# A change to a kernel

A Trainium2 kernel in raw Bass. Each change is traced through the code before it is run; then its result is given, and at the end why.

## The inputs

From the reference program:

~~~python
D_MODEL = 1024
BATCH = 1
SEQ = 512
DEPTH = 1
N_META = 16
BLOCK = 128
PAD = BLOCK - N_META
WINDOW = 128
A_HEADS = 8
A_KV_HEADS = 2
A_HEAD_DIM = 64
B_HEADS = 8
B_HEAD_DIM = 64
B_Q_RANK = 256
B_KV_RANK = 128
IDX_HEADS = 4
IDX_DIM = 64
TOPK_MAX = 256
N_BUCKETS = 32
MAX_DISTANCE = 128
TOTAL_HEADS = A_HEADS + B_HEADS
D_FF = -(-8 * D_MODEL // (3 * 256)) * 256
EPS = 1e-6
NEG = -1e30
IN_WIDTHS = (A_HEADS * A_HEAD_DIM, A_KV_HEADS * A_HEAD_DIM, A_KV_HEADS * A_HEAD_DIM,
             B_Q_RANK, B_KV_RANK, IDX_HEADS * IDX_DIM, IDX_DIM, IDX_HEADS, 2 * D_MODEL)
IN_SPLITS = tuple(sum(IN_WIDTHS[:i + 1]) for i in range(len(IN_WIDTHS) - 1))
D_IN = sum(IN_WIDTHS)
HEAD_DIM = 64
A_HEADS_2 = D_MODEL // 256
A_V_DIM = 2 * HEAD_DIM
A_WIDTH = A_HEADS_2 * A_V_DIM
B_HEADS_2 = D_MODEL // 128
B_KV_HEADS = max(1, B_HEADS_2 // 4)
B_GROUP = B_HEADS_2 // B_KV_HEADS
B_WIDTH = B_HEADS_2 * HEAD_DIM
D_FF_2 = -(-8 * D_MODEL // (3 * 256)) * 256
VA_W = A_WIDTH
def setup_inputs(seed=0):
    out = dict(first_inputs(seed))
    for name, value in second_inputs(seed + 1).items():
        if name != "x":
            out[name + "_2"] = value
    return out
def setup_inputs(seed=0):
    import zlib
    import numpy as np
    out = dict(_drawn_inputs(seed))
    spreads = {}
    factors = {'b_gates': 8.0,
     'q_norm_g': 8.0,
     'kv_norm_g': 4.826,
     'idx_k_ln_g': 3.27,
     'idx_k_ln_b': 5.704,
     'sinks': 8.0,
     'norm_mix_2': 3.536,
     'lambda_q1_2': 8.0,
     'lambda_k1_2': 3.091,
     'subln_gain_2': 6.679,
     'sink_logits_2': 64.0,
     'norm_ffn_2': 4.061,
     'norm_final_2': 8.052,
     'lambda_q2_2': 8.0,
     'lambda_k2_2': 8.0}
    for name, (base, spread) in spreads.items():
        noise = np.random.default_rng([zlib.crc32(name.encode()), seed]).standard_normal(out[name].shape)
        drawn = base * np.exp(spread * noise) if base else spread * noise
        out[name] = jnp.asarray(drawn.astype(out[name].dtype))
    for name, factor in factors.items():
        out[name] = (out[name] * factor).astype(out[name].dtype)
    return out
~~~

## The kernel

This version passes the check below. Parts that the changes do not touch are left out, as marked.

~~~python
from contextlib import ExitStack
import numpy as np
import concourse.bass as bass
from concourse import mybir
F32 = mybir.dt.float32
F32R = mybir.dt.float32r
BF16 = mybir.dt.bfloat16
I32 = mybir.dt.int32
ACT = mybir.ActivationFunctionType
ALU = mybir.AluOpType
AX_X = mybir.AxisListType.X
P = 128
D = 1024
KD = D // P
SEQ = 512
NB = SEQ // P
META = 16
NKEY = META + SEQ
MC = NB
# ... lines 20 to 23 left out
HD = 64
NH = 8
# ... lines 26 to 30 left out
QSCALE = HD ** -0.5
LAMBDA0 = 0.8 - 0.6
RSQRT_SEED = float(0x5F3759DF)
NEAR = 2 * P
LEN_A = NEAR + P - 1
LEN_B = NKEY + P - 1
# ... lines 37 to 46 left out
    for length, far in ((LEN_A, P), (LEN_B, 1 << 20)):
# ... lines 48 to 59 left out
PHASES = [("kv1", 4, KD, 1), ("bq1", 2, KD, 1), ("iq1", 2, KD, 1), ("aq1", 4, KD, 2), ("uq1", 4, 2, 1),
# ... lines 61 to 66 left out
PAIRS = {n: s // 2 for n, s, _, _ in PHASES}
# ... lines 68 to 85 left out
class Tally:
    def __init__(self, eng, sem):
        self.eng, self.sem, self.n, self.off = eng, sem, 0, 0
    def link(self, ins):
        ins.then_inc(self.sem, 1)
        self.n += 1
        self.eng.wait_ge(self.sem, self.off + self.n)
# ... lines 93 to 124 left out
        for h in range(NH):
            yield i, h, lo, n * P, w, m, bias, [(lo + c, w + P * c) for c in range(n)]
def two_banks(ap, width):
# ... lines 128 to 138 stand in the diff
        def sem(name):
            return ctx.enter_context(nc.semaphore(name))
        base = -(-nc.sbuf_base // 32) * 32
        top = [base]
        size = {F32: 4, F32R: 4, BF16: 2, I32: 4}
        def at(name, shape, offset, dt=F32):
            n = int(np.prod(shape[1:])) * size[dt]
            assert offset + n <= nc.sbuf_usable_end, (name, offset + n - nc.sbuf_usable_end)
            return nc.alloc_sbuf_tensor_at(name, shape, dt, offset=offset), -(-(offset + n) // 32) * 32
        def keep(name, shape, dt=F32):
            tensor, top[0] = at(name, shape, top[0], dt)
            return tensor
        hT = keep("hT", [P, KD, SEQ])
        stage = keep("stage", [P, 2, NFH * P])
        wh = keep("wh", [P, 2, NFH * P], F32R)
        wl = keep("wl", [P, 2, NFH * P], F32R)
        Rk = keep("Rk", [P, NKEY])
# ... lines 156 to 162 stand in the diff
        g12 = keep("g12", [P, KD])
        kvg = keep("kvg", [P, P])
        ikg = keep("ikg", [P, 2, HD])
        sinkb = keep("sinkb", [P, 2, NH])
        nsink = keep("nsink", [P, 2, NH])
# ... lines 168 to 173 stand in the diff
        iwn = keep("iwn", [P, NB, 4])
        negm = keep("negm", [P, 2 * NB * NH])
        rsum = keep("rsum", [P, 2 * NB * NH])
        st = keep("st", [P, 12, NH])
# ... lines 178 to 192 left out
        hn = keep("hn", [P, 2, KD, NKEY], F32R)
# ... lines 194 to 206 left out
        aqT, o = at("aqT", [P, 4, SEQ], ar0)
        biasA, o = at("biasA", [P, NH, NEAR], o)
        kz, o = at("kz", [P, NH, NKEY], ar0)
        biasB, o = at("biasB", [P, NH, NKEY], o)
        akz, o = at("akz", [P, 2, NKEY], o)
        avn, o = at("avn", [P, NB + 1, P], o)
        cT, o = at("cT", [P, NKEY], o)
# ... lines 214 to 216 left out
        acc, o = at("acc", [P, NB, NKEY], o1)
# ... lines 218 to 223 left out
        bkvT, o = at("bkvT", [P, NKEY], o2)
        ikwT, o = at("ikwT", [P, NKEY], o)
        avT, o = at("avT", [P, NKEY], o)
# ... lines 227 to 233 stand in the diff
        o = max(o, o3)
        causal, o = at("causal", [P, NKEY], o)
        assert o4 <= o
        tail = o
        qT, o = at("qT", [P, 4, SEQ], tail)
        selm, _ = at("selm", [P, NB, NKEY], o, BF16)
        diag, o6 = at("diag", [P, NB, P], o)
        sq, o6 = at("sq", [P, SEQ], o6)
# ... lines 242 to 247 left out
        bqg, o7 = at("bqg", [P, 2, 2, SEQ], o7, F32R)
# ... lines 249 to 276 left out
        psS = ctx.enter_context(nc.psum_tensor("psS", [P, 4, 512], F32))
# ... lines 278 to 283 left out
        psT = ctx.enter_context(nc.psum_tensor("psT", [P, 2, 512], F32))
        def fin_bank(n, half):
            return psS[:, n, :] if half == 0 else (psL[:, 0, :], psL[:, 1, :], psT[:, 0, :], psS[:, 0, :])[n]
        fA_row = nc.dram_tensor("bias_row_A", [NH, LEN_A], F32).ap()
        fB_row = nc.dram_tensor("bias_row_B", [NH, LEN_B], F32).ap()
        fA_dram = nc.dram_tensor("bias_by_distance_A", [P, NH, LEN_A + 1], F32).ap()
        fB_dram = nc.dram_tensor("bias_by_distance_B", [P, NH, LEN_B + 1], F32).ap()
        w_in = [sem(f"w_in{b}") for b in range(2)]
        hi = [sem(f"hi{b}") for b in range(2)]
        lo = [sem(f"lo{b}") for b in range(2)]
        mm = [sem(f"mm{b}") for b in range(2)]
        ev = [sem(f"ev{b}") for b in range(2)]
        x_in = [sem(f"x_in{q}") for q in range(4)]
        dve_own = sem("dve_own")
        pool_own = sem("pool_own")
        meta_in, g1_in, rows_in, tab_in, vec_in, wuk_in, lam_in, lam_sum = [
# ... lines 300 to 306 stand in the diff
            sem(n) for n in "nat_t nat_taken nat_ok key_t key_taken bqhi bqlo".split()]
# ... lines 308 to 314 stand in the diff
            ph[n] = {k: sem(f"{n}_{k}") for k in "s neg p pt ptx pv meta es on".split()}
        oT_mm, o_hi, o_lo = [sem(n) for n in "oT_mm o_hi o_lo".split()]
        mix_ok, mix_hi, mix_lo, t_ok, hid_ok, hid_hi, hid_lo = [
            sem(n) for n in "mix_ok mix_hi mix_lo t_ok hid_ok hid_hi hid_lo".split()]
        h_sq, h_sq2, hg_hi, hg_lo = [sem(n) for n in "h_sq h_sq2 hg_hi hg_lo".split()]
        biasD_ok, biasW_ok, dist_ok, df_sum, y_sq, lam_e = [
            sem(n) for n in "biasD_ok biasW_ok dist_ok df_sum y_sq lam_e".split()]
        fin_gain, fin_rms, fin_out = sem("fin_gain"), sem("fin_rms"), sem("fin_out")
        fin_t, fin_ok = [sem("fin_t0"), sem("fin_t1")], [sem("fin_ok0"), sem("fin_ok1")]
# ... lines 324 to 329 left out
        def _(sp):
            def load(name, i, b, src, col, piece=0, width=P):
# ... lines 332 to 335 left out
                sp.dma_start(slot[:, :, piece:piece + width], src[:, :, bass.ds(col, width)]).then_inc(w_in[b], 16)
# ... lines 337 to 343 left out
            for name, n in ROWS[1:]:
                src = t[name].rearrange("a (k p) -> (a k) p", p=P) if len(t[name].shape) == 2 else t[name].rearrange("(k p) -> k p", p=P)
                sp.dma_start(rows[ROW[name]:ROW[name] + n, :], src).then_inc(rows_in, 16)
# ... lines 347 to 401 left out
        @block.gpsimd
        def _(pool):
            own = Tally(pool, pool_own)
# ... lines 405 to 411 stand in the diff
            own.link(pool.affine_select(out=mine8[:], in_=mine8[:], compare_op=ALU.is_ge, fill=0.0, base=META - 1,
                                        pattern=[[META, NH]], channel_multiplier=-1))
            own.link(pool.memset(tab[BUCKETS:BUCKETS + 1, :], NEG))
            own.link(pool.memset(Rk[:, 0:META], 1.0))
            pool.memset(ones[:], 1.0).then_inc(consts, 1)
            for l, name in enumerate(("sinks", "sink_logits_2")):
                src = t[name]
                pool.dma_start(sinkb[:, l, :], bass.AP(tensor=src.tensor, offset=0, ap=[[0, P], [1, NH]])).then_inc(vec_in, 16)
            pool.dma_start(kvg[:], bass.AP(tensor=t["kv_norm_g"].tensor, offset=0, ap=[[0, P], [1, P]])).then_inc(vec_in, 16)
            for n, name in enumerate(("idx_k_ln_g", "idx_k_ln_b")):
# ... lines 422 to 427 stand in the diff
            pool.affine_select(out=causal[:], in_=causal[:], compare_op=ALU.is_ge, fill=NEG, base=NKEY - P,
                               pattern=[[-1, NKEY]], channel_multiplier=1).then_inc(zeros, 1)
            def low(name, i, b):
                pool.wait_ge(hi[b], PAIR0[name] + i + 1)
                n = KC[name] * P
                pool.tensor_tensor(wl[:, b, 0:n], stage[:, b, 0:n], wh[:, b, 0:n].bitcast(F32), ALU.subtract).then_inc(lo[b], 1)
            def low_pair(name, i):
                low(name, i, 0)
                low(name, i, 1)
# ... lines 437 to 465 stand in the diff
                if j >= 3:
                    pool.wait_ge(ph["la"]["neg"], j - 2)
                pool.tensor_tensor(biasM[:, j % 3, 0:K], biasB[:, h, NKEY - K:NKEY], selm[:, i, 0:K], ALU.add).then_inc(biasM_ok, 1)
# ... lines 469 to 475 stand in the diff
            pool.wait_ge(ph["w1"]["neg"], NB * NH)
            for g in range(2):
                other = slice((1 - g) * HD, (2 - g) * HD)
                pool.memset(kz[other, :, :].rearrange("p (c g) k -> p c g k", g=2)[:, :, g, :], 0.0).then_inc(kz_zero, 1)
# ... lines 480 to 493 left out
            def bias_window(h0, h1):
                for h in range(h0, h1):
                    pool.tensor_scalar(biasW[:, h, META:META + WIN2], tmp[:, 0, 0:WIN2],
                                       -(2.0 ** -(h + 1.0)), None, ALU.mult).then_inc(biasW_ok, 1)
# ... lines 498 to 506 stand in the diff
            low_pair("qb2", 0)
            low_pair("qb2", 1)
            bias_block(0)
# ... lines 510 to 521 left out
        def _(act):
# ... lines 523 to 526 left out
            def high(name, i, b):
                act.wait_ge(w_in[b], 16 * (LOAD0[name] + LOADS[name]) + i * (16 * LOADS[name]))
                if not (name == "kv1" and isinstance(i, int) and i == 0):
                    act.wait_ge(mm[b], PAIR0[name] + i)
                n = KC[name] * P
                act.activation(wh[:, b, 0:n], stage[:, b, 0:n], ACT.Copy).then_inc(hi[b], 1)
            def high_next(name, i, last):
                if not last:
                    high(name, i + 1, 0)
                elif AFTER[name]:
                    high(AFTER[name], 0, 0)
            def only_high(name):
                if PAIRS[name] == 2:
                    high(name, 0, 1)
                    high_next(name, 0, False)
                elif PAIRS[name] > 2:
                    with act.Fori(0, PAIRS[name] - 1) as i:
                        high(name, i, 1)
                        high_next(name, i, False)
                high(name, PAIRS[name] - 1, 1)
                high_next(name, PAIRS[name] - 1, True)
            for k in range(KD):
# ... lines 549 to 553 left out
                act.activation(hT[:, k, :], x_bank(k), ACT.Copy).then_inc(x_taken, 1)
# ... lines 555 to 563 left out
            act.activation(hn[:, 0, :, 0:META], metaT[:, 0, :, :], ACT.Copy).then_inc(mhi, 1)
# ... lines 565 to 571 left out
                act.activation(junk[:], xin[:, n, :], ACT.Square, accum_out=st[:, 0, n:n + 1]).then_inc(x_sq, 1)
            high("kv1", 1, 0)
            act.wait_ge(lam_sum, 1)
# ... lines 575 to 602 stand in the diff
                        if step % 2 == 0:
                            high(f"gates{l}", step // 2, 1)
                        else:
                            high_next(f"gates{l}", step // 2, step == 2 * KD - 1)
# ... lines 607 to 620 left out
            def take_turn(p, n, width, dst):
# ... lines 622 to 624 left out
                act.activation(dst[:, n % 2, 0:width], psT[:, n % 2, 0:width], ACT.Copy).then_inc(p["ptx"], 1)
            def heads_high(m, dst, gain=1.0, before={}):
                for i in range(NB):
# ... lines 628 to 630 left out
                    act.activation(dst[:, 0, :, i * P:(i + 1) * P], psS[:, i, :].rearrange("p (c q) -> p c q", c=4),
                                   ACT.Copy, scale=gain).then_inc(o_hi, 1)
# ... lines 633 to 643 left out
            def odd_keys(c):
                act.wait_ge(kz_mm, c + 1)
                act.activation(as_halves(kz[HD:P, 2 * c + 1, :], NKEY), kz_banks(c)[HD:P, :, 0:NKEY // 2], ACT.Copy).then_inc(kz_odd, 1)
# ... lines 647 to 649 left out
            for c in (1, 3):
                act.wait_ge(vB_mm, c + 1)
                act.activation(vB[:, c, :], vB_bank(c), ACT.Copy).then_inc(vB_a, 1)
# ... lines 653 to 660 left out
            def branches(l):
                name, m0 = f"br{l}", (l - 1) * KD
                def pair(i, last):
# ... lines 664 to 667 left out
                    act.activation(mix[:, 0, bass.ds(i, 1), :], mix32[:, 2, :], ACT.Copy).then_inc(mix_hi, 1)
# ... lines 669 to 793 left out
        def _(v):
# ... lines 795 to 797 left out
            def low(name, i, b):
                if name in POOL_LOW:
                    return
                v.wait_ge(hi[b], PAIR0[name] + i + 1)
                n = KC[name] * P
                v.tensor_tensor(wl[:, b, 0:n], stage[:, b, 0:n], wh[:, b, 0:n].bitcast(F32), ALU.subtract).then_inc(lo[b], 1)
            def low_next(name, i, last):
                if not last:
                    low(name, i + 1, 0)
                elif AFTER[name]:
                    low(AFTER[name], 0, 0)
# ... lines 809 to 830 left out
            def x_low(k):
                g = ROW["attn_norm_g"] + k
                v.wait_ge(x_taken, k + 1)
                v.scalar_tensor_tensor(out=hn[:, 1, k, META:], in0=hT[:, k, :], scalar=gvec[:, g:g + 1],
                                       in1=hn[:, 0, k, META:].bitcast(F32), op0=ALU.mult, op1=ALU.subtract).then_inc(xlo, 1)
            v.wait_ge(gvec_t, 1)
            v.tensor_copy(gvec[:, 0:KD], psT[:, 1, 0:KD]).then_inc(gvec_ok, 1)
            v.wait_ge(gvec_ok, 1)
            def meta_low(count):
                v.wait_ge(mhi, count)
                v.tensor_tensor(hn[:, 1, :, 0:META], metaT[:, count - 1, :, :], hn[:, 0, :, 0:META].bitcast(F32), ALU.subtract).then_inc(mlo, 1)
# ... lines 842 to 853 left out
            v.tensor_copy(gvec[:, KD:], psT[:, 1, KD:NROWS]).then_inc(gvec_ok, 1)
# ... lines 855 to 878 left out
            v.wait_ge(consts, 1)
# ... lines 880 to 882 left out
            v.tensor_copy(R, psT[:, 1, :]).then_inc(R_ok, 1)
            v.wait_ge(R_ok, 1)
            def start_rest():
# ... lines 886 to 891 left out
                v.wait_ge(f_mm, 1)
                v.tensor_copy(fA[:], psL[0:NH, 0, 0:LEN_A]).then_inc(fA_ok, 1)
                v.wait_ge(f_mm, 2)
                v.tensor_copy(fB[:, 0:512], psL[0:NH, 1, :])
                v.tensor_copy(fB[:, 512:LEN_B], psT[0:NH, 0, 0:LEN_B - 512]).then_inc(fA_ok, 1)
# ... lines 897 to 899 left out
            def take_keys(name, i, b, dst):
                done(name, i, b)
                v.tensor_tensor(as_halves(dst, NKEY), psS[:, 2 * b:2 * b + 2, 0:NKEY // 2], as_halves(Rk[:], NKEY), ALU.mult).then_inc(ev[b], 1)
            def take_scaled(name, i, b, dst, by, scale=1.0):
                done(name, i, b)
                v.scalar_tensor_tensor(out=dst, in0=psL[:, b, :], scalar=scale, in1=by, op0=ALU.mult, op1=ALU.mult).then_inc(ev[b], 1)
            def split_keys(name, i, b, dst, again=0):
# ... lines 907 to 914 stand in the diff
                ins.then_inc(ev[b], 1)
            keys = [bkvT[:], ikwT[:], None, avT[:]]
            for i in range(2):
# ... lines 918 to 931 left out
            v.wait_ge(ev[0], PAIR0["bq1"] + 1)
            v.wait_ge(ev[1], PAIR0["bq1"] + 1)
            dv.link(v.tensor_tensor(sq[:], bqT[:, 0, :], bqT[:, 0, :], ALU.mult))
            dv.link(v.tensor_tensor(tmp[:, 0, :], bqT[:, 1, :], bqT[:, 1, :], ALU.mult))
            v.tensor_tensor(sq[:], sq[:], tmp[:, 0, :], ALU.add).then_inc(ssq_in, 1)
            v.wait_ge(zeros, 1)
            v.wait_ge(nat_t, 1)
            for n, dst in enumerate((cn, ikn, avn)):
                dv.link(v.tensor_copy(dst[:, 0:NB, :], psS[:, n, :].rearrange("p (c f) -> p c f", c=NB)))
# ... lines 941 to 952 stand in the diff
            dv.link(v.tensor_tensor(t5, cn[:], cn[:], ALU.mult))
            dv.link(v.tensor_reduce(st[:, 6, 0:NC], t5, AX_X, ALU.add))
            dv.link(v.tensor_scalar(st[:, 7, 0:NC], st[:, 6, 0:NC], 1.0 / P, EPS, ALU.mult, ALU.add))
            rsqrt(st[:, 7, 0:NC], rs[:, 0:NC], NC)
# ... lines 957 to 965 stand in the diff
            dv.link(v.tensor_reduce(st[:, 6, 0:NC], ik, AX_X, ALU.add))
            dv.link(v.tensor_scalar(st[:, 7, 0:NC], st[:, 6, 0:NC], 1.0 / HD, None, ALU.mult))
            dv.link(v.tensor_tensor(ikx[:], ik, spread(st[:, 7, 0:NC], HD), ALU.subtract))
            dv.link(v.tensor_tensor(t5, ikx[:], ikx[:], ALU.mult))
            dv.link(v.tensor_reduce(st[:, 6, 0:NC], t5, AX_X, ALU.add))
            dv.link(v.tensor_scalar(st[:, 7, 0:NC], st[:, 6, 0:NC], 1.0 / HD, EPS, ALU.mult, ALU.add))
            rsqrt(st[:, 7, 0:NC], rs[:, 0:NC], NC)
            dv.link(v.tensor_tensor(ikx[:], ikx[:], spread(rs[:, 0:NC], HD), ALU.mult))
            dv.link(v.tensor_tensor(ikx[:], ikx[:], ikg[:, 0, :].unsqueeze(1).broadcast_to([P, NC, HD]), ALU.mult))
# ... lines 975 to 1017 stand in the diff
                    if GATE_DONE[l][step] == j - 1:
                        name, (i, b) = f"gates{l}", divmod(step, 2)
# ... lines 1020 to 1022 left out
                        v.tensor_tensor(tmp[:, b, :], psL[:, b, :], R, ALU.mult).then_inc(ev[b], 1)
            best = st[:, 9, :]
            ROUNDS = TOPK // 8
            def top_rounds(j):
                blk, n = divmod(j, ROUNDS // 2)
                K = META + P * (blk + 1)
# ... lines 1029 to 1031 left out
                if n == ROUNDS // 2 - 1:
                    v.tensor_scalar(selm[:, blk, 0:K], acc[:, blk, 0:K], TAKEN / 2, NEG, ALU.is_gt, ALU.mult).then_inc(sel_ok, 1)
# ... lines 1034 to 1036 left out
            def sink_sum(p, l, i):
                v.wait_ge(p["neg"], NH * (i + 1))
                v.tensor_tensor(st[:, 2, :], sinkb[:, l, :], negm[:, i * NH:(i + 1) * NH], ALU.add).then_inc(p["es"], 1)
            def sink_normed(p, i, dst, turns):
# ... lines 1041 to 1044 left out
                v.tensor_tensor(dst[:, i, :].rearrange("p (h d) -> p h d", h=NH), psS[:, 2 * (i % 2) + 1, :].rearrange("p (h d) -> p h d", h=NH),
                                spread(st[:, 5, :], HD), ALU.mult).then_inc(p["on"], 1)
            def heads_low(m, dst, gain=1.0, before=None):
                for i in range(NB):
                    if before:
                        before(i)
                    v.wait_ge(o_hi, NB * m + i + 1)
                    c = slice(i * P, (i + 1) * P)
# ... lines 1053 to 1059 stand in the diff
                if j < len(units):
                    i, h, _, W, _ = units[j]
                    v.wait_ge(p["s"], j + 1)
# ... lines 1063 to 1071 left out
            def even_keys(c):
                v.wait_ge(kz_mm, c + 1)
                v.tensor_copy(as_halves(kz[0:HD, 2 * c, :], NKEY), kz_banks(c)[0:HD, :, 0:NKEY // 2]).then_inc(kz_even, 1)
# ... lines 1075 to 1082 left out
            v.tensor_tensor(vM[:].rearrange("p (h d) -> p h d", h=NH), vB_bank(NB).rearrange("p (h d) -> p h d", h=NH),
                            spread(mine8[:], HD), ALU.mult).then_inc(vB_d, 1)
            def stack_meta(p, u, cols, dst):
# ... lines 1086 to 1089 left out
                v.tensor_copy(dst[:, i % 2, h * META:(h + 1) * META], cols).then_inc(p["meta"], 1)
            units = list(latent_units())
            p = ph["la"]
            for j in range(len(units) + 5):
                if j < len(units):
                    i, h, K, _ = units[j]
# ... lines 1096 to 1104 left out
                if j >= NH + 4 and (j - 4) % NH == 0:
# ... lines 1106 to 1108 left out
                    v.tensor_tensor(on[:, i, :].rearrange("p (h d) -> p h d", h=NH), psL[:, i % 2, :].rearrange("p (h d) -> p h d", h=NH),
                                    spread(st[:, 5, :], HD), ALU.mult).then_inc(p["on"], 1)
            heads_low(1, oB)
            def branches(l):
                name, m0 = f"br{l}", (l - 1) * KD
                def pair(i, last):
                    low(name, i, 1)
                    done(name, i, 0)
                    v.scalar_tensor_tensor(out=mix32[:, 0, :], in0=gate[:, bass.ds(i, 1), :], scalar=1.0, in1=psL[:, 0, :],
                                           op0=ALU.add, op1=ALU.mult).then_inc(ev[0], 1)
                    low_next(name, i, last)
                    done(name, i, 1)
                    v.scalar_tensor_tensor(out=mix32[:, 1, :], in0=gate[:, bass.ds(i + KD, 1), :], scalar=1.0, in1=psL[:, 1, :],
                                           op0=ALU.add, op1=ALU.mult).then_inc(ev[1], 1)
                    for b in range(2):
                        v.wait_ge(ev[b], PAIR0[name] + i + 1)
                    v.tensor_tensor(mix32[:, 2, :], mix32[:, 0, :], mix32[:, 1, :], ALU.add).then_inc(mix_ok, 1)
# ... lines 1126 to 1363 left out
        def _(pe):
            def product(name, i, b, x, meta=0, made=None, between={}):
                pe.wait_ge(lo[b], PAIR0[name] + i + 1)
                if not (name == "kv1" and isinstance(i, int) and i == 0):
                    pe.wait_ge(ev[b], PAIR0[name] + i)
                kc = KC[name]
                parts = [(psL[:, b, :], META, NKEY)] if x is hn else [(psL[:, b, :], 0, SEQ)]
                if meta:
                    half = NKEY // 2
                    parts = [(psS[:, 2 * b + 1, 0:half], half, NKEY), (psS[:, 2 * b, 0:half], 0, half)]
                for m, (dst, c0, c1) in enumerate(parts):
                    if m and meta > 1:
                        pe.wait_ge(mlo, meta - 1)
                    for k in range(kc):
                        if (m, k) in between:
                            between[m, k]()
                        if made and m == 0:
                            pe.wait_ge(made[0], made[1] + k + 1)
                        for n, (w, part) in enumerate(((wh, 0), (wh, 1), (wl, 0))):
                            ins = pe.matmul(dst, w[:, b, k * P:(k + 1) * P], x[:, part, k, c0:c1], start=k + n == 0, stop=k == kc - 1 and n == 2)
                ins.then_inc(mm[b], 1)
            def products(name, x, first=0, meta=0, made=None):
                if made:
                    product(name, first, 0, x, made=made)
                    product(name, first, 1, x)
                    first += 1
                if PAIRS[name] - first > 2:
                    with pe.Fori(first, PAIRS[name]) as i:
                        for b in range(2):
                            product(name, i, b, x, meta=meta)
                else:
                    for i in range(first, PAIRS[name]):
                        for b in range(2):
                            product(name, i, b, x, meta=meta)
# ... lines 1398 to 1403 left out
            pe.wait_ge(consts, 1)
            pe.wait_ge(g1_in, 16)
            pe.transpose(psT[:, 1, 0:KD], rows[0:KD, :], ident[0:KD, 0:KD]).then_inc(gvec_t, 1)
            def meta_columns():
# ... lines 1408 to 1415 left out
                pe.transpose(psT[:, 1, 0:NROWS], rows[:], ident[0:NROWS, 0:NROWS]).then_inc(gvec_t, 1)
# ... lines 1417 to 1430 left out
            pe.matmul(psL[0:NH, 0, 0:LEN_A], tab[:, 0:NH], hotA[:], start=True, stop=True).then_inc(f_mm, 1)
            pe.matmul(psL[0:NH, 1, :], tab[:, NH:2 * NH], hotB[:, 0:512], start=True, stop=True)
            pe.matmul(psT[0:NH, 0, 0:LEN_B - 512], tab[:, NH:2 * NH], hotB[:, 512:LEN_B], start=True, stop=True).then_inc(f_mm, 1)
            products("kv1", hn, first=1, meta=1)
            pe.wait_ge(fA_ok, 2)
# ... lines 1436 to 1438 left out
            for n, src in enumerate((bkvT, ikwT, avT)):
                for c in range(NB):
                    pe.transpose(psS[:, n, c * P:(c + 1) * P], src[:, META + c * P:META + (c + 1) * P], ident[:])
                ins = pe.transpose(psT[0:META, 0, n * P:(n + 1) * P], src[:, 0:META], ident[:])
            ins.then_inc(nat_t, 1)
            products("iq1", hn)
# ... lines 1445 to 1480 stand in the diff
                    if k0 == 0:
                        pe.wait_ge(lo[b], PAIR0[name] + i + 1)
                        pe.wait_ge(ev[b], PAIR0[name] + i)
# ... lines 1484 to 1494 left out
            def heads_out(m, src, normed=None, counts=(), before=None):
                for i in range(NB):
# ... lines 1497 to 1499 left out
                        pe.wait_ge(normed, counts[i])
                    if m == 3:
                        pe.wait_ge(o_lo, 2 * NB + i + 1)
# ... lines 1503 to 1508 stand in the diff
            for j in range(len(units) + 3):
                if j < len(units):
                    i, h, k0, W, _ = units[j]
                    if j >= 2:
                        pe.wait_ge(p["neg"], j - 1)
                    pe.matmul(psS[:, 2 * (j % 2), 0:W], aqT[:, h % 4, i * P:(i + 1) * P], akz[:, h // 4, k0:k0 + W], start=True, stop=True).then_inc(p["s"], 1)
# ... lines 1515 to 1542 left out
            def head_values(c):
                if c == NB:
                    pe.wait_ge(cm8_ok, 1)
# ... lines 1546 to 1560 left out
            pe.wait_ge(sel_ok, NB)
# ... lines 1562 to 1564 left out
            for j in range(len(units) + 4):
                if j < len(units):
                    i, h, K, _ = units[j]
# ... lines 1568 to 1638 left out
            product("kv2", 0, 0, hn, meta=3, made=(hg_lo, KD), between={(1, 2): sums_of_both})
            product("kv2", 0, 1, hn, meta=1, between={(1, 1): spread_both})
            products("kv2", hn, first=1, meta=1)
# ... lines 1642 to 1648 stand in the diff
                ins = pe.transpose(psT[:, 0, h * P:(h + 1) * P], vm8[:, h].rearrange("p h m -> p (h m)"), ident[:])
# ... lines 1650 to 1655 stand in the diff
            pe.transpose(psT[:, 1, 0:P], vm8[:, 4].rearrange("p h m -> p (h m)"), ident[:]).then_inc(nat_t, 1)
            products("qa2", hn, first=1)
            products("qb2", hn)
# ... lines 1659 to 1662 left out
            for j in range(16 + 4):
                if j < 16:
                    i, h = divmod(j, 4)
                    for m in range(2):
# ... lines 1667 to 1672 left out
                        pe.matmul(psS[:, 2 * m + 1, 0:NKEY // 2], q, kaT[r, h, NKEY // 2:NKEY], start=True, stop=True).then_inc(p["s"], 1)
# ... lines 1674 to 1694 left out
            for j in range(len(units) + 4):
# ... lines 1696 to 1720 left out
                for n, u, i in turns_at(j - 3):
                    pe.wait_ge(p["ptx"], n + 1)
                    if u is None:
                        pe.matmul(psS[:, 2 * (i % 2) + 1, :], PTb[:, n % 2, 0:P], vbM[:], start=False, stop=True, skip_group_check=True).then_inc(p["pv"], 1)
# ... lines 1725 to 1772 left out
~~~

## The check

Each version is built for the chip and then run in the instruction-level simulator with its race detector on. The run must end, and the outputs must be finite and agree with the reference within bounds. A version can fail by a data race, a semaphore race, a deadlock, NaN or inf, wrong values, a read of memory that it has not written, or a refusal by the build. The simulator fills memory that was never written with NaN and refuses most reads of bytes that still belong to an earlier tile.

## Change 1, to the kernel above

~~~diff
--- before.py
+++ after.py
@@ -128,11 +128,11 @@
     return ap[:, :, 0:width // 2] if width > 512 else ap[:, 0, 0:width]
 def as_halves(ap, width):
     return ap.rearrange("p (a b) -> p a b", a=2) if width > 512 else ap
-GATE_QUARTERS = {1: [1] * 6 + [2] * 29, 2: [4] + [2] * 24 + [1] * 10 + [2]}
+GATE_QUARTERS = {1: [5] + [1] * 7 + [2] * 26, 2: [4] + [2] * 24 + [1] * 10 + [2]}
 GATE_START = {l: [n for n, c in enumerate(q) for _ in range(c)][0::4] for l, q in GATE_QUARTERS.items()}
 GATE_DONE = {l: [n for n, c in enumerate(q) for _ in range(c)][3::4] for l, q in GATE_QUARTERS.items()}
 assert all(sum(q) == 4 * 2 * KD for q in GATE_QUARTERS.values())
-UQ_AFTER = {3: (0, 1), 7: (1, 0), 11: (1, 1)}
+GATE_EARLY = 4
 Y_NORM = [8, 10, 12, 14]
 def build(nc, t, out):
     with ExitStack() as ctx:
@@ -156,7 +156,6 @@
         R = Rk[:, META:NKEY]
         tmp = keep("tmp", [P, 2, SEQ])
         ident = keep("ident", [P, P])
-        identb = keep("identb", [P, P], BF16)
         ones = keep("ones", [P, P])
         gvec = keep("gvec", [P, NROWS])
         bhalf = keep("bhalf", [P, 2 * KD])
@@ -168,6 +167,7 @@
         tab = keep("tab", [BUCKETS + 1, 2 * NH])
         wuv = keep("wuv", [P, NH * HD])
         wuk = keep("wuk", [P, NH * HD])
+        ikz = keep("ikz", [P, 2, NKEY])
         cm8 = keep("cm8", [P, NH, META])
         mine8 = keep("mine8", [P, NH])
         metaT = keep("metaT", [P, 2, KD, META])
@@ -227,7 +227,6 @@
         ikn, o = at("ikn", [P, NB + 1, P], o)
         ikx, o = at("ikx", [P, NB + 1, HD], o)
         iqT, o3 = at("iqT", [P, 2, SEQ], o2)
-        ikz, o3 = at("ikz", [P, 2, NKEY], o3)
         relu, o3 = at("relu", [P, 2, NKEY], o3)
         on, o4 = at("on", [P, NB, SEQ], o2)
         PTa, o4 = at("PTa", [P, 2, NEAR], o4)
@@ -300,7 +299,7 @@
             sem(n) for n in "meta_in g1_in rows_in tab_in vec_in wuk_in lam_in lam_sum".split()]
         consts, zeros, gvec_t, gvec_ok, x_t, x_taken, xlo, x_sq, meta_sq, meta_ok, meta_t, metaT_ok, mhi, mlo = [
             sem(n) for n in "consts zeros gvec_t gvec_ok x_t x_taken xlo x_sq meta_sq meta_ok meta_t metaT_ok mhi mlo".split()]
-        f_mm, fA_ok, f_row, f_out, bias_in = [sem(n) for n in "f_mm fA_ok f_row f_out bias_in".split()]
+        f_mm, fA_ok, f_row, f_out, biasA_in, biasB_in = [sem(n) for n in "f_mm fA_ok f_row f_out biasA_in biasB_in".split()]
         diag_ok, bcast, R_ok, ssq_in, ssq_mm = [
             sem(n) for n in "diag_ok bcast R_ok ssq_in ssq_mm".split()]
         nat_t, nat_taken, nat_ok, key_t, key_taken, bqhi, bqlo = [
@@ -308,7 +307,7 @@
         kz_mm, kz_even, kz_odd, kz_zero, vB_mm, vB_a, vB_d, cm8_ok, biasM_ok, vm8_ok = [
             sem(n) for n in "kz_mm kz_even kz_odd kz_zero vB_mm vB_a vB_d cm8_ok biasM_ok vm8_ok".split()]
         lg_mm, lg_taken, lg_used = [sem(n) for n in "lg_mm lg_taken lg_used".split()]
-        sel_ok = sem("sel_ok")
+        sel_ok, keys_zero = sem("sel_ok"), sem("keys_zero")
         th_ok = [sem(f"th_ok{b}") for b in range(2)]
         ph = {}
         for n in ("w1", "la", "df", "w2"):
@@ -405,7 +404,6 @@
             own.link(pool.memset(ident[:], 0.0))
             own.link(pool.affine_select(out=ident[:], in_=ident[:], compare_op=ALU.not_equal, fill=1.0, base=0,
                                         pattern=[[-1, P]], channel_multiplier=1))
-            own.link(pool.tensor_copy(identb[:], ident[:]))
             own.link(pool.memset(mine8[:], 1.0))
             own.link(pool.affine_select(out=mine8[:], in_=mine8[:], compare_op=ALU.is_ge, fill=0.0, base=0,
                                         pattern=[[-META, NH]], channel_multiplier=1))
@@ -422,6 +420,13 @@
                 pool.dma_start(ikg[:, n, :], bass.AP(tensor=t[name].tensor, offset=0, ap=[[0, P], [1, HD]])).then_inc(vec_in, 16)
             for n, name in enumerate(("lambda_q1_2", "lambda_k1_2", "lambda_q2_2", "lambda_k2_2")):
                 pool.dma_start(lam4[:, n, :], bass.AP(tensor=t[name].tensor, offset=0, ap=[[0, P], [1, HD]])).then_inc(lam_in, 16)
+            pool.wait_ge(consts, 1)
+            zeroed = 0
+            for tile_ in (akz, ikz):
+                for g in range(2):
+                    pool.memset(tile_[(1 - g) * HD:(2 - g) * HD, g, :], 0.0).then_inc(keys_zero, 1)
+                    zeroed += 1
+                    pool.wait_ge(keys_zero, zeroed)
             for tile_ in (cn, ikn, avn):
                 pool.memset(tile_[:, MC, :], 0.0)
             own.link(pool.memset(causal[:], 0.0))
@@ -437,29 +442,33 @@
             def lows(name):
                 with pool.Fori(0, PAIRS[name]) as i:
                     low_pair(name, i)
-            def copies(row, dram, length):
-                pool.dma_start(dram[:, :, 0:length], row.unsqueeze(0).broadcast_to([P, NH, length])).then_inc(f_out, 16)
-            def windows(dram, length, tile_, width):
+            def copies(row, dram, length, h0, h1):
+                pool.dma_start(dram[:, h0:h1, 0:length], row[h0:h1].unsqueeze(0).broadcast_to([P, h1 - h0, length])).then_inc(f_out, 16)
+            def windows(dram, length, tile_, width, h0, h1, signal):
                 pitch = NH * (length + 1)
-                src = bass.AP(tensor=dram.tensor, offset=P - 1, ap=[[pitch - 1, P], [length + 1, NH], [1, width]])
-                pool.dma_start(tile_[:], src).then_inc(bias_in, 16)
+                src = bass.AP(tensor=dram.tensor, offset=P - 1 + h0 * (length + 1), ap=[[pitch - 1, P], [length + 1, h1 - h0], [1, width]])
+                pool.dma_start(tile_[:, h0:h1, :], src).then_inc(signal, 16)
             pool.wait_ge(fA_ok, 2)
             pool.dma_start(fA_row[:], fA[:]).then_inc(f_row, 16)
             pool.dma_start(fB_row[:], fB[:]).then_inc(f_row, 16)
             pool.wait_ge(f_row, 2 * 16)
-            copies(fA_row, fA_dram, LEN_A)
-            copies(fB_row, fB_dram, LEN_B)
+            copies(fA_row, fA_dram, LEN_A, 0, NH)
             low_pair("iq1", 0)
-            pool.wait_ge(f_out, 2 * 16)
-            windows(fA_dram, LEN_A, biasA, NEAR)
+            pool.wait_ge(f_out, 16)
+            windows(fA_dram, LEN_A, biasA, NEAR, 0, NH, biasA_in)
             low_pair("aq1", 0)
-            windows(fB_dram, LEN_B, biasB, NKEY)
             low_pair("aq1", 1)
+            pool.wait_ge(key_taken, 2)
+            pool.tensor_copy(cm8[:], cT[:, 0:META].unsqueeze(1).broadcast_to([P, NH, META])).then_inc(cm8_ok, 1)
             low_pair("uq1", 0)
             low_pair("uq1", 1)
-            pool.wait_ge(key_taken, 1)
-            pool.tensor_copy(cm8[:], cT[:, 0:META].unsqueeze(1).broadcast_to([P, NH, META])).then_inc(cm8_ok, 1)
-            lows("gates1")
+            for i in range(PAIRS["gates1"]):
+                if 2 <= i < 6:
+                    pool.wait_ge(f_out, 16 * i)
+                    windows(fB_dram, LEN_B, biasB, NKEY, 2 * i - 4, 2 * i - 2, biasB_in)
+                if 1 <= i < 5:
+                    copies(fB_row, fB_dram, LEN_B, 2 * i - 2, 2 * i)
+                low_pair("gates1", i)
             def mask_bias(j):
                 i, h, K, _ = la_units[j]
                 pool.wait_ge(sel_ok, i + 1)
@@ -469,7 +478,7 @@
             la_units = list(latent_units())
             for b in range(2):
                 pool.wait_ge(mm[b], PAIR0["br1"])
-            pool.wait_ge(bias_in, 2 * 16)
+            pool.wait_ge(biasB_in, 4 * 16)
             for j in range(3):
                 mask_bias(j)
             pool.wait_ge(biasM_ok, 3)
@@ -498,9 +507,9 @@
             for b in range(2):
                 pool.wait_ge(ev[b], PAIR0["kv2"] + 4)
             pool.tensor_copy(vm8[:, 0:4], vaT[:, :, 0:META].unsqueeze(2).broadcast_to([P, 4, NH, META])).then_inc(vm8_ok, 1)
+            low_pair("qa2", 0)
             pool.wait_ge(ev[1], PAIR0["kv2"] + 5)
             pool.tensor_copy(vm8[:, 4], vbT[:, 0:META].unsqueeze(1).broadcast_to([P, NH, META])).then_inc(vm8_ok, 1)
-            low_pair("qa2", 0)
             low_pair("qa2", 1)
             pool.wait_ge(dist_ok, 2)
             pool.memset(biasD[:, :, 0:META], 0.0)
@@ -575,28 +584,41 @@
             act.activation(lam[:, 2:4], lam[:, 0:2], ACT.Exp).then_inc(lam_e, 1)
             high("kv1", 1, 1)
             high_next("kv1", 1, True)
-            for name in ("bq1", "iq1", "aq1"):
-                only_high(name)
+            only_high("bq1")
+            high("iq1", 0, 1)
             act.wait_ge(ssq_in, 1)
             for k in range(2):
                 g = ROW["q_norm_g"] + k
                 act.activation(bqg[:, 0, k, :], bqT[:, k, :], ACT.Copy, scale=gvec[:, g:g + 1]).then_inc(bqhi, 1)
+            for i in range(2):
+                high("aq1", 0, i)
+            high("aq1", 1, 0)
+            act.wait_ge(key_t, 1)
+            act.activation(cT[:, META:NKEY], psS[:, 0, :], ACT.Copy)
+            act.activation(cT[:, 0:META], psT[:, 0, 0:META], ACT.Copy).then_inc(key_taken, 1)
+            def relu_of(u0, u1):
+                for u in range(u0, u1):
+                    K = META + P * (u // 4 + 1)
+                    act.wait_ge(lg_mm, u + 1)
+                    if u >= 2:
+                        act.wait_ge(lg_used, u - 1)
+                    src = psS[:, 2 * (u % 2):2 * (u % 2) + 2, :]
+                    if K > 512:
+                        act.activation(relu[:, u % 2, :].rearrange("p (a b) -> p a b", a=2), src[:, :, 0:K // 2], ACT.Relu).then_inc(lg_taken, 1)
+                    else:
+                        act.activation(relu[:, u % 2, 0:K], src[:, 0, 0:K], ACT.Relu).then_inc(lg_taken, 1)
+            high("aq1", 1, 1)
+            relu_of(0, 4)
+            high("uq1", 0, 0)
+            relu_of(4, 8)
             high("uq1", 0, 1)
+            relu_of(8, 9)
             high("uq1", 1, 0)
-            for u in range(4 * NB):
-                K = META + P * (u // 4 + 1)
-                act.wait_ge(lg_mm, u + 1)
-                if u >= 2:
-                    act.wait_ge(lg_used, u - 1)
-                src = psS[:, 2 * (u % 2):2 * (u % 2) + 2, :]
-                if K > 512:
-                    act.activation(relu[:, u % 2, :].rearrange("p (a b) -> p a b", a=2), src[:, :, 0:K // 2], ACT.Relu).then_inc(lg_taken, 1)
-                else:
-                    act.activation(relu[:, u % 2, 0:K], src[:, 0, 0:K], ACT.Relu).then_inc(lg_taken, 1)
-                if u == 5:
-                    high("uq1", 1, 1)
-                if u == 9:
-                    high_next("uq1", 1, True)
+            relu_of(9, 10)
+            high("uq1", 1, 1)
+            relu_of(10, 11)
+            high("gates1", 0, 0)
+            relu_of(11, 16)
             def gate_high(l, j):
                 for step in range(2 * KD):
                     if GATE_START[l][step] == j:
@@ -907,8 +929,8 @@
                 done(name, i, b)
                 for g in range(2):
                     mine, other = slice(g * HD, (g + 1) * HD), slice((1 - g) * HD, (2 - g) * HD)
-                    v.memset(dst[other, g, :], 0.0)
                     if again:
+                        v.memset(dst[other, g, :], 0.0)
                         v.tensor_copy(dst[mine, g, NKEY:NKEY + again], psS[mine, 2 * b, 0:again])
                     ins = v.tensor_tensor(as_halves(dst[mine, g, 0:NKEY], NKEY), psS[mine, 2 * b:2 * b + 2, 0:NKEY // 2],
                                           as_halves(Rk[mine, :], NKEY), ALU.mult)
@@ -941,12 +963,6 @@
                 ins = v.tensor_copy(dst[0:META, MC, :], psT[0:META, 0, n * P:(n + 1) * P])
             ins.then_inc(nat_taken, 1)
             v.wait_ge(nat_taken, 1)
-            low("iq1", 0, 1)
-            take_scaled("iq1", 0, 0, iqT[:, 0, :], R)
-            low_next("iq1", 0, True)
-            take_scaled("iq1", 0, 1, iqT[:, 1, :], R)
-            low("aq1", 0, 1)
-            take_scaled("aq1", 0, 0, aqT[:, 0, :], R, QSCALE)
             NC = NB + 1
             flat = tmp[:, :, :].rearrange("p a n -> p (a n)")
             t5 = flat[:, 0:NC * P].rearrange("p (c f) -> p c f", c=NC)
@@ -957,9 +973,7 @@
             dv.link(v.tensor_tensor(cn[:], cn[:], spread(rs[:, 0:NC], P), ALU.mult))
             v.wait_ge(vec_in, 80)
             v.tensor_tensor(cn[:], cn[:], kvg[:].unsqueeze(1).broadcast_to([P, NC, P]), ALU.mult).then_inc(nat_ok, 1)
-            low_next("aq1", 0, False)
-            take_scaled("aq1", 0, 1, aqT[:, 1, :], R, QSCALE)
-            low("aq1", 1, 1)
+            take_scaled("iq1", 0, 0, iqT[:, 0, :], R)
             t5 = flat[:, 0:NC * HD].rearrange("p (c f) -> p c f", c=NC)
             ik = ikn[:, :, 0:HD]
             dv.link(v.tensor_scalar(iwn[:], ikn[:, 0:NB, HD:HD + 4], (4 * HD) ** -0.5, None, ALU.mult))
@@ -975,43 +989,49 @@
             for c in range(2):
                 ins = v.tensor_tensor(ikn[:, :, c * HD:(c + 1) * HD], ikx[:], ikg[:, 1, :].unsqueeze(1).broadcast_to([P, NC, HD]), ALU.add)
             ins.then_inc(nat_ok, 1)
-            take_scaled("aq1", 1, 0, aqT[:, 2, :], R, QSCALE)
-            low_next("aq1", 1, True)
+            take_scaled("iq1", 0, 1, iqT[:, 1, :], R)
             v.wait_ge(ssq_mm, 1)
             dv.link(v.tensor_scalar(st[:, 7, 0:4], psT[:, 1, 0:4], 1.0 / 256, EPS, ALU.mult, ALU.add))
             rsqrt(st[:, 7, 0:4], rs[:, 0:4], 4)
             diagonals(diag, rs[:, 0:4]).then_inc(diag_ok, 1)
+            take_scaled("aq1", 0, 0, aqT[:, 0, :], R, QSCALE)
+            v.wait_ge(key_t, 1)
+            for g in range(2):
+                mine = slice(g * HD, (g + 1) * HD)
+                v.tensor_copy(ikz[mine, g, META:NKEY], psS[mine, 1, :])
+                ins = v.tensor_copy(ikz[mine, g, 0:META], psS[mine, 3, 0:META])
+            ins.then_inc(key_taken, 1)
             v.wait_ge(bqhi, 2)
             for k in range(2):
                 g = ROW["q_norm_g"] + k
                 v.scalar_tensor_tensor(out=bqg[:, 1, k, :], in0=bqT[:, k, :], scalar=gvec[:, g:g + 1], in1=bqg[:, 0, k, :].bitcast(F32),
                                        op0=ALU.mult, op1=ALU.subtract).then_inc(bqlo, 1)
-            take_scaled("aq1", 1, 1, aqT[:, 3, :], R, QSCALE)
-            low("uq1", 0, 1)
-            v.wait_ge(key_t, 1)
-            v.tensor_copy(cT[:, META:NKEY], psS[:, 0, :])
-            v.tensor_copy(cT[:, 0:META], psT[:, 0, 0:META])
-            for g in range(2):
-                mine, other = slice(g * HD, (g + 1) * HD), slice((1 - g) * HD, (2 - g) * HD)
-                v.memset(ikz[other, g, :], 0.0)
-                v.tensor_copy(ikz[mine, g, META:NKEY], psS[mine, 1, :])
-                ins = v.tensor_copy(ikz[mine, g, 0:META], psT[mine, 0, META:2 * META])
-            ins.then_inc(key_taken, 1)
+            take_scaled("aq1", 0, 1, aqT[:, 1, :], R, QSCALE)
             v.wait_ge(bcast, 2)
             v.tensor_copy(sq[:], psT[:, 1, :]).then_inc(R_ok, 1)
             v.wait_ge(R_ok, 2)
+            v.wait_ge(bqlo, 2)
+            def add_logits(u0, u1):
+                for u in range(u0, u1):
+                    i, h = divmod(u, 4)
+                    K = META + P * (i + 1)
+                    v.wait_ge(lg_taken, u + 1)
+                    if h:
+                        v.wait_ge(lg_used, u)
+                    v.scalar_tensor_tensor(out=acc[:, i, 0:K], in0=relu[:, u % 2, 0:K], scalar=iwn[:, i, h:h + 1],
+                                           in1=acc[:, i, 0:K] if h else causal[:, NKEY - K:NKEY], op0=ALU.mult, op1=ALU.add).then_inc(lg_used, 1)
+            add_logits(0, 4)
+            take_scaled("aq1", 1, 0, aqT[:, 2, :], R, QSCALE)
+            add_logits(4, 8)
+            take_scaled("aq1", 1, 1, aqT[:, 3, :], R, QSCALE)
             take_scaled("uq1", 0, 0, qT[:, 0, :], sq[:], QSCALE)
-            for u in range(4 * NB):
-                i, h = divmod(u, 4)
-                K = META + P * (i + 1)
-                v.wait_ge(lg_taken, u + 1)
-                if h:
-                    v.wait_ge(lg_used, u)
-                v.scalar_tensor_tensor(out=acc[:, i, 0:K], in0=relu[:, u % 2, 0:K], scalar=iwn[:, i, h:h + 1],
-                                       in1=acc[:, i, 0:K] if h else causal[:, NKEY - K:NKEY], op0=ALU.mult, op1=ALU.add).then_inc(lg_used, 1)
-                if u in UQ_AFTER:
-                    n, b = UQ_AFTER[u]
-                    take_scaled("uq1", n, b, qT[:, 2 * n + b, :], sq[:], QSCALE)
+            add_logits(8, 9)
+            take_scaled("uq1", 0, 1, qT[:, 1, :], sq[:], QSCALE)
+            add_logits(9, 11)
+            take_scaled("uq1", 1, 0, qT[:, 2, :], sq[:], QSCALE)
+            add_logits(11, 12)
+            take_scaled("uq1", 1, 1, qT[:, 3, :], sq[:], QSCALE)
+            add_logits(12, 16)
             v.wait_ge(lg_used, 4 * NB)
             def gate_part(l, j):
                 for step in range(2 * KD):
@@ -1053,7 +1073,7 @@
                     v.scalar_tensor_tensor(out=dst[:, 1, :, c], in0=psS[:, i, :].rearrange("p (c q) -> p c q", c=4), scalar=gain,
                                            in1=dst[:, 0, :, c].bitcast(F32), op0=ALU.mult, op1=ALU.subtract).then_inc(o_lo, 1)
             dv.link(v.tensor_scalar(nsink[:], sinkb[:], -1.0, None, ALU.mult))
-            v.wait_ge(bias_in, 2 * 16)
+            v.wait_ge(biasA_in, 16)
             units = list(window1_units())
             p = ph["w1"]
             for j in range(len(units) + 4):
@@ -1445,36 +1465,51 @@
             pe.wait_ge(ssq_in, 1)
             pe.wait_ge(R_ok, 1)
             sums(sq, 0).then_inc(ssq_mm, 1)
-            products("aq1", hn)
+            product("aq1", 0, 0, hn)
             pe.wait_ge(nat_ok, 2)
             pe.wait_ge(nat_taken, 1)
             for n, src in enumerate((cn, ikn)):
                 for c in range(NB):
                     pe.transpose(psS[:, n, c * P:(c + 1) * P], src[:, c, :], ident[:])
-                ins = pe.transpose(psT[:, 0, n * META:(n + 1) * META], src[0:META, MC, :], ident[0:META, 0:META])
+                ins = pe.transpose(psS[:, 3, 0:META] if n else psT[:, 0, 0:META], src[0:META, MC, :], ident[0:META, 0:META])
             ins.then_inc(key_t, 1)
+            product("aq1", 0, 1, hn)
             pe.wait_ge(diag_ok, 2)
             spread_rms(1, diag).then_inc(bcast, 1)
+            def logits(u):
+                def unit():
+                    i, h = divmod(u, 4)
+                    K = META + P * (i + 1)
+                    if u == 0:
+                        pe.wait_ge(key_taken, 2)
+                        pe.wait_ge(keys_zero, 4)
+                    if u >= 2:
+                        pe.wait_ge(lg_taken, u - 1)
+                    q = iqT[:, h // 2, i * P:(i + 1) * P]
+                    if K > 512:
+                        pe.matmul(psS[:, 2 * (u % 2), 0:K // 2], q, ikz[:, h % 2, 0:K // 2], start=True, stop=True)
+                        ins = pe.matmul(psS[:, 2 * (u % 2) + 1, 0:K // 2], q, ikz[:, h % 2, K // 2:K], start=True, stop=True)
+                    else:
+                        ins = pe.matmul(psS[:, 2 * (u % 2), 0:K], q, ikz[:, h % 2, 0:K], start=True, stop=True)
+                    ins.then_inc(lg_mm, 1)
+                return unit
+            product("aq1", 1, 0, hn, between={(0, 4 + n): logits(n) for n in range(4)})
+            product("aq1", 1, 1, hn, between={(0, 1 + 2 * n): logits(4 + n) for n in range(4)})
             pe.wait_ge(bqlo, 2)
             product("uq1", 0, 0, bqg)
-            pe.wait_ge(key_taken, 1)
-            for u in range(4 * NB):
-                i, h = divmod(u, 4)
-                K = META + P * (i + 1)
-                if u >= 2:
-                    pe.wait_ge(lg_taken, u - 1)
-                q = iqT[:, h // 2, i * P:(i + 1) * P]
-                if K > 512:
-                    pe.matmul(psS[:, 2 * (u % 2), 0:K // 2], q, ikz[:, h % 2, 0:K // 2], start=True, stop=True)
-                    ins = pe.matmul(psS[:, 2 * (u % 2) + 1, 0:K // 2], q, ikz[:, h % 2, K // 2:K], start=True, stop=True)
-                else:
-                    ins = pe.matmul(psS[:, 2 * (u % 2), 0:K], q, ikz[:, h % 2, 0:K], start=True, stop=True)
-                ins.then_inc(lg_mm, 1)
-                if u in UQ_AFTER:
-                    product("uq1", *UQ_AFTER[u], bqg)
+            logits(8)()
+            product("uq1", 0, 1, bqg)
+            logits(9)()
+            product("uq1", 1, 0, bqg)
+            logits(10)()
+            logits(11)()
+            product("uq1", 1, 1, bqg)
+            logits(12)()
+            logits(13)()
             def gate_quarters(l, j, part):
                 name, before, count = f"gates{l}", sum(GATE_QUARTERS[l][:j]), (GATE_QUARTERS[l] + [0, 0])[j]
                 mine = range(before, before + count - count // 2) if part == 0 else range(before + count - count // 2, before + count)
+                mine = [quarter for quarter in mine if l == 2 or quarter >= GATE_EARLY]
                 for quarter in mine:
                     i, b = divmod(quarter // 4, 2)
                     k0 = quarter % 4 * (KD // 4)
@@ -1503,6 +1538,7 @@
                     for c in range(4):
                         ins = pe.transpose(psS[:, i, c * P:(c + 1) * P], src[:, i, c * P:(c + 1) * P], ident[:])
                     ins.then_inc(oT_mm, 1)
+            product("gates1", 0, 0, hn, between={(0, 2): logits(14), (0, 5): logits(15)})
             pe.wait_ge(lg_taken, 4 * NB)
             units = list(window1_units())
             p = ph["w1"]
@@ -1642,7 +1678,7 @@
             product("qa2", 0, 0, hn)
             for b in range(2):
                 pe.wait_ge(ev[b], PAIR0["qa2"])
-            pe.wait_ge(vm8_ok, 2)
+            pe.wait_ge(vm8_ok, 1)
             for h in range(4):
                 for c in range(NB):
                     pe.transpose(psS[:, h, c * P:(c + 1) * P], vaT[:, h, META + c * P:META + (c + 1) * P], ident[:])
@@ -1650,6 +1686,7 @@
             ins.then_inc(nat_t, 1)
             product("qa2", 0, 1, hn)
             pe.wait_ge(nat_taken, 2)
+            pe.wait_ge(vm8_ok, 2)
             pe.wait_ge(R_ok, 4)
             for c in range(NB):
                 pe.transpose(psS[:, 0, c * P:(c + 1) * P], vbT[:, META + c * P:META + (c + 1) * P], ident[:])
~~~

### Trace

1. Diff inventory, in order.
 - `GATE_QUARTERS[1]` is reshaped; `UQ_AFTER` gives way to `GATE_EARLY = 4`.
 - `identb` is removed; `ikz` moves from the `o3` chain to `keep`, so `relu` drops.
 - `bias_in` splits into `biasA_in` and `biasB_in`; `keys_zero` is new.
 - Pool zeroes `akz` and `ikz`, splits the B bias DMAs by head pairs, moves `cm8`, and unrolls gates1.
 - Pool and PE reorder `vm8` and qa2.
 - ACT reorders its highs, copies `cT` from psS 0 and psT 0, and runs `relu_of`.
 - DVE makes `memset` conditional on `again`, reorders its takes, fills `ikz` from psS 1 and 3, and runs `add_logits`.
 - PE interleaves `logits(u)` with products and runs gates1 group 0 early.

2. Layout relative to `o2`. bkvT, ikwT and avT take 2112 B each, to 6336; ikn is 2560, to 8896; ikx is 1280, to 10176. iqT is 0..4096, and relu is now 4096..8320, over avT and ikn. Who still reads those when ACT first writes relu? ACT waits `lg_mm` 1, and `logits(0)` follows PE's transposes of ikn and DVE's `key_taken`. DVE's own read of ikn into `iwn` precedes `nat_ok` 2. avT was consumed before `nat_t`. The overlap is ordered.

3. `o = max(o, o3)` falls from 12544 to 10176, so causal is 10176..12288. on plus PTa ends at 8192 + 2048 = 10240, so `assert o4 <= o` holds, but PTa overlaps causal's first 64 bytes. The last printed read of causal is u=12, on DVE. PTa is written in w1 after DVE's `v.wait_ge(lg_used, 4 * NB)` and its `neg`. Any later causal reader would be in left-out lines; none is printed. On space, `keep` grows 4224 − 256 while the tail shrinks 2368, so growth is near 1.6 KiB; the total cannot be formed.

4. Zero halves. `split_keys` with `again=0` now writes only the `mine` half of akz. Pool's four memsets each raise `keys_zero`, and PE's `logits(0)` waits `keys_zero` 4, ahead of the w1 matmuls that read akz. For ikz, DVE writes the mine halves and Pool the others; the same wait covers Pool's, and `key_taken` 2 covers DVE's. Early tenants of akz's address are in left-out lines.

5. Keys. PE transposes into psS 0, psS 1, psT 0 and `psS[:, 3, 0:META]`, raising `key_t`. ACT reads psS 0 and psT 0 while DVE reads psS 1 and 3. PE meanwhile writes psL 1, psT 1 and, in aq1 (1,0), psL 0. The Trainium skill's PSUM page makes simultaneous access to one bank and quadrant an error; these banks differ. `key_taken` gets one increment from each of ACT and DVE. Can one stand for the other? Both waiters, Pool for cm8 and PE for logits, ask for 2, which needs both.

6. ACT's early run. `only_high("bq1")` ends with iq1 (0,0); then iq1 (0,1), `ssq_in`, bqg, aq1 (0,0), (0,1), (1,0). The aq1 (1,0) high needs `mm[0]` from product aq1 (0,0), which PE issues before its `nat_ok` wait. DVE's `ev[0]` for iq1 comes after the first `nat_ok`, itself free of aq1. No cycle. bqg is now written earlier; whether its address has a live tenant then is hidden.

7. Logits, first trips. PE aq1 (1,0) runs logits 0..3 at k=4..7; logits 2 waits `lg_taken` 1. ACT reaches relu 0 after high aq1 (1,1), which needs `mm[1]` from aq1 (0,1), already issued by PE. Relu 2 needs `lg_used` 1; DVE reaches `add_logits(0,4)` after `bcast` 2, which PE issues before aq1 (1,0). The chain moves.

8. Middle trips. In aq1 (1,1), logits 6 waits `lg_taken` 5, that is relu 4, after high uq1 (0,0); that high needs `mm[0]` of aq1 (1,0), done. Relu 4 needs `lg_used` 3, met. Product uq1 (0,1) needs `ev[1]` from take aq1 (1,1), after `add_logits(4,8)`; relu 4..7 depend only on logits issued inside aq1 (1,1). Product uq1 (1,1) needs high (1,1) after relu 9, and logits 9 precedes it. Its `ev[1]` comes from take uq1 (0,1), after add 8.

9. Last trips. Logits 12 waits `lg_taken` 11 and logits 13 waits 12; relu 11 follows high gates1 (0,0), whose `mm[0]` comes from uq1 (1,0). Logits 14 and 15 sit in gates1 group 0, whose `lo[0]` comes from Pool's first gates low. Relu 15 needs `lg_used` 14. All sixteen are produced and consumed once. The psS slot of unit u is rewritten only after `lg_taken` u−1.

10. acc is written earlier, and its neighbours on o1 are hidden. The printed order places `bqlo` 2, ACT's `bqhi` 2 and `key_t` before the first acc write, so bqT and cn readers have finished.

11. Gates: 5 + 7 + 52 = 64 quarters over 34 j values. At j=0 part 0 is quarters 0..2, filtered out; part 1 is 3 and 4, leaving 4, group 1. ACT at j=0 runs high (0,1) and high (1,0); the latter needs `mm[0]` of group 0, finished before w1. Could quarter 4 block the high it needs? High (0,1) waits on PE only for `mm[1]` of uq1, and the `s` matmul of j=0 is printed as issued first. Quarter 8 falls at j=4, DONE of group 1 at j=3, and the last DONE is 33, taken by DVE at 34 of 0..35. No group is lost.

12. Bias B. `f_out` is 16 after copy A; i=1 issues heads 0..2, and i=2 waits 32, reads heads 0..2 and copies 2..4. At i=5 the wait is 80, with all five copies issued. Every wait equals all increments issued so far, so no later DMA can fill the count. The largest offset, 127 + 527 = 654, lies inside 655. Reads and concurrent copies touch different heads. Pool waits `biasB_in` 64, all four windows; DVE waits `biasA_in` 16.

13. Pool now does `low_pair("qa2", 0)` between the vm8 writes. PE reads `vm8[:, 0:4]` after `vm8_ok` 1 and `vm8[:, 4]` after 2, and Pool's increments arrive in that order. cm8 waits `key_taken` 2, before uq1's lows; neither increment depends on uq1.

14. Forecast: no failure follows from the printed lines. The riskiest new access is relu over ikn together with the earlier logits, closed by `pe.wait_ge(key_taken, 2)` and `lg_mm`. The remaining doubt is hidden address sharing for akz, bqg and causal. A pass is expected.

Verdict before the run: it passes the check (chance of passing: 77 in 100).

### Result

The version passed the check.

## Why change 1 passed

A near version failed with a semaphore race:

~~~text
SemaphoreRace: Pool (I-738) waits for semaphore $141 f_out >= 32, which can be met by Pool (I-731) (incremented it to 32) and also by Pool (I-736) (incremented it to 48): on hardware the wait may pass after either.
~~~

From that version to this one (the hunks that bear on the fault; 5 others are left out):

~~~diff
--- before.py
+++ after.py
@@ -464,9 +464,9 @@
             low_pair("uq1", 1)
             for i in range(PAIRS["gates1"]):
+                if 2 <= i < 6:
+                    pool.wait_ge(f_out, 16 * i)
+                    windows(fB_dram, LEN_B, biasB, NKEY, 2 * i - 4, 2 * i - 2, biasB_in)
                 if 1 <= i < 5:
                     copies(fB_row, fB_dram, LEN_B, 2 * i - 2, 2 * i)
-                if 2 <= i < 6:
-                    pool.wait_ge(f_out, 16 * i)
-                    windows(fB_dram, LEN_B, biasB, NKEY, 2 * i - 4, 2 * i - 2)
                 low_pair("gates1", i)
             def mask_bias(j):
~~~

The place most likely to break is `f_out`, one semaphore shared by five copies. In `for i in range(PAIRS["gates1"])` the wait and `windows(...)` stand before that trip's `copies(...)`. At i=2 copy A and the first B copy have been issued, 2 × 16 = 32, and the wait asks for `16 * i` = 32. At i=5 all five copies give 80 and the wait asks for 80. Every wait therefore needs every increment issued so far, and no later copy can stand in.

The near version issued `copies` first. At i=2 a third copy was in flight when the wait asked for 32. The message names that: the wait I-738 can be met by I-731 (to 32) or I-736 (to 48), likely the copies of i=1 and i=2.

The rule comes from the message, and the DMA page of the Trainium skill gives the hardware reason: engines finish independently, so a later DMA's increments can fill an earlier count. The window could then read B rows not yet landed (not run).

The near version's `windows(...)` call for B passes no `signal`, so its A and B windows likely still shared `bias_in`. Its waits on that semaphore are not printed; a wait of DVE for the A window alone could be met by a B window in the same way, unless that B window is ordered after the wait or after the A window's increment, but the message does not name it. `biasA_in` and `biasB_in` now separate the two: 16 of 16 and 64 of 64.

The trace in hindsight. The forecast was right, and step 12 decided it by counting `f_out` against the copies issued at each trip. Step 14 ranked the relu overlay as riskiest; the near run failed at `f_out`.

Step 8 is false where it says "relu 4..7 depend only on logits issued inside aq1 (1,1)": they also wait for `lg_used` 3 to 6, which `add_logits` supplies. The chain still moves.

Step 2 says relu is "over avT and ikn"; relu's 4096..8320 also covers the last 128 bytes of ikwT (2112..4224), whose transposes precede `nat_t` as well.

Steps 3, 4, 6 and 10 rested partly on left-out lines about space or address sharing. The pass settles the doubts about address sharing for the simulator only.

To carry over. When a loop splits one DMA into several that share a semaphore, count at each wait the increments already issued: the wait should ask for all of them, except any that are ordered after the ones it counts, and moving a `dma_start` across the wait changes that count.
